# A change to a kernel

A Trainium2 kernel in Tile. Each change is traced through the code before it is run; then its result is given, and at the end why.

## The inputs

From the reference program:

~~~python
D_MODEL = 1024
BATCH = 1
SEQ = 1024
DEPTH = 2
MEM_LEN = 256
HEAD_DIM = 64
ROPE_THETA = 10000.0
NORM_EPS = 1e-6
BLOCK = 128
SWA_HEADS = 8
SWA_KV_HEADS = 2
SWA_WINDOW = 128
MLA_HEADS = 8
MLA_Q_RANK = 384
MLA_KV_RANK = 256
MLA_NOPE_DIM = 64
MLA_ROPE_DIM = 32
MLA_V_DIM = 64
A_Q = SWA_HEADS * HEAD_DIM
A_KV = SWA_KV_HEADS * HEAD_DIM
EVEN_IN = A_Q + 2 * A_KV + MLA_Q_RANK + MLA_KV_RANK + MLA_ROPE_DIM
EVEN_SPLITS = [A_Q, A_Q + A_KV, A_Q + 2 * A_KV, A_Q + 2 * A_KV + MLA_Q_RANK,
               A_Q + 2 * A_KV + MLA_Q_RANK + MLA_KV_RANK]
EVEN_OUT = SWA_HEADS * HEAD_DIM + MLA_HEADS * MLA_V_DIM
DIL_HEADS = D_MODEL // HEAD_DIM
DIL_PATTERNS = ((128, 1), (512, 4), (2048, 16))
X_HEADS = 4
X_HEAD_DIM = 128
FFN_HIDDEN = -(-8 * D_MODEL // (3 * 256)) * 256
kernel_name = 'hybrid_swa_mla_dilated_block'
~~~

The reference program's inputs, by name, type and shape:

~~~text
x: float32 [1, 1024, 1024]
mem: float32 [1, 256, 1024]
positions: int32 [1, 1024]
l0_mix_norm: float32 [1024]
l0_w_in: float32 [1024, 1440]
l0_sinks: float32 [8]
l0_q_norm: float32 [384]
l0_w_uq: float32 [384, 768]
l0_kv_norm: float32 [256]
l0_w_ukv: float32 [256, 1024]
l0_w_out: float32 [1024, 1024]
l0_x_norm: float32 [1024]
l0_mem_norm: float32 [1024]
l0_w_xq: float32 [1024, 512]
l0_w_xkv: float32 [1024, 1024]
l0_w_xo: float32 [512, 1024]
l0_ffn_norm: float32 [1024]
l0_w_gate: float32 [1024, 2816]
l0_w_up: float32 [1024, 2816]
l0_w_down: float32 [2816, 1024]
l1_mix_norm: float32 [1024]
l1_w_qkv: float32 [1024, 3072]
l1_w_out: float32 [1024, 1024]
l1_x_norm: float32 [1024]
l1_mem_norm: float32 [1024]
l1_w_xq: float32 [1024, 512]
l1_w_xkv: float32 [1024, 1024]
l1_w_xo: float32 [512, 1024]
l1_ffn_norm: float32 [1024]
l1_w_gate: float32 [1024, 2816]
l1_w_up: float32 [1024, 2816]
l1_w_down: float32 [2816, 1024]
final_norm: float32 [1024]
~~~

## The kernel

This version passes the check below. Parts that the changes do not touch are left out, as marked.

~~~python
import math
from contextlib import ExitStack
import numpy as np
import concourse.bass as bass
import concourse.tile as tile
from concourse import mybir
F32 = mybir.dt.float32
F32R = mybir.dt.float32r
I32 = mybir.dt.int32
AF = mybir.ActivationFunctionType
ALU = mybir.AluOpType
AX = mybir.AxisListType
PSUM = bass.MemoryType.PSUM
DRAM = bass.MemoryType.DRAM
P = 128
S = 1024
D = 1024
# ... lines 18 to 22 left out
MEM = 256
SC64 = 64.0 ** -0.5
SC96 = 96.0 ** -0.5
# ... lines 26 to 37 stand in the diff
    i = np.arange(P)[:, None]
    ident = np.eye(P, dtype=np.float32)
    j = np.arange(S)[None, :]
    d = (S - P) + i - j
    mult = ((d >= 0) & (d <= 128)).astype(np.int64)
# ... lines 43 to 51 left out
    inv = np.stack([np.tile(f64, 4), np.tile(f32, 8), 1 - 2 * odd, odd], 1).astype(np.float32)
# ... lines 53 to 64 left out
class Carve:
    def __init__(self, tiles):
        self.left = [[t, 0] for t in tiles]
# ... lines 68 to 74 left out
class Ring:
    def __init__(self, items):
        self.items, self.i = items, 0
    def next(self):
# ... lines 79 to 88 stand in the diff
class Until:
    def __init__(self, cond):
        self.cond = cond
class Builder:
    def __init__(self, tc, I, out):
        self.tc, self.nc, self.I, self.out = tc, tc.nc, I, out
        self.es = ExitStack()
        self.done = set()
        self.stores = []
    def pool(self, es, name, bufs, **k):
        return es.enter_context(self.tc.tile_pool(name=name, bufs=bufs, **k))
    def move(self, dst, src):
        self.nc.sync.dma_start(dst.bitcast(F32), src.bitcast(F32))
    def lo(self, out, x, h, eng="pool"):
        e = self.nc.gpsimd if eng == "pool" else self.nc.vector
        e.tensor_sub(out, x, h.bitcast(F32))
# ... lines 105 to 109 left out
    def xtile(self, name):
        t = self.big(name, F32)
        return [t[:, i * D:(i + 1) * D] for i in range(4)]
    def a4w(self):
        return self.A4.tile([P, 1024], F32R, tag="a4", name="a4")
    def a4(self):
        t = self.a4w()
# ... lines 117 to 163 stand in the diff
            for j, (a, b) in enumerate(((sh, mh), (sh, ml), (sl, mh))):
                self.nc.tensor.matmul(ps, a, b, start=(3 * i + j == 0), stop=(3 * i + j == n - 1))
            yield 3 * ps.shape[-1] / 512
    def g_projA(self, ps, wt, acts):
        return self.g_mm3(ps, [(wt[0][:, k], wt[1][:, k], a[0], a[1]) for k, a in enumerate(acts)])
# ... lines 169 to 178 left out
        us = iter(us)
        u = next(us)
        wt = u[0]()
# ... lines 182 to 188 left out
    def later(self, f):
        self.flush()
        self.stores.append(f)
# ... lines 192 to 245 left out
    def bcast(self, pool, src, n, tag):
        t = pool.tile([P, n], F32, tag=tag, name=tag)
        self.nc.sync.dma_start(t, bass.AP(tensor=src.tensor, offset=src.offset, ap=[[0, P], [1, n]]))
        return t
    def gain(self, name):
# ... lines 251 to 265 stand in the diff
        ss = self.st.tile([P, 4], F32, tag="ss", name="ss")
        for i, x in enumerate(xs):
            self.nc.scalar.activation(self.scratch(), x, AF.Square, accum_out=ss[:, i:i + 1])
        r = self.rstd(ss[:, :len(xs)], len(xs), D)
# ... lines 270 to 272 left out
    def g_turn(self, s, xn, dst):
        for k0 in (0, 4):
            ps = s.ps()
            v = ps.rearrange("p (k t) -> p k t", t=P)
            for k in range(4):
                self.nc.tensor.transpose(v[:, k, :], xn[:, (k0 + k) * P:(k0 + k + 1) * P], self.ident)
            h, l = dst(k0)
            self.split_ps(h, l, v)
            yield 2
    def g_norm_T(self, s, xs, g, dst, gap0=0, gap=0, one=False):
        nc = self.nc
        r = None if one else (yield from self.g_rms(xs))
        prev = None
        for i, x in enumerate(xs):
            if one:
                f = yield from self.g_rms([x])
            else:
                f = r[:, i:i + 1]
            xn = self.scratch()
            nc.vector.scalar_tensor_tensor(xn, x, f, g, op0=ALU.mult, op1=ALU.mult)
            if prev is None:
                yield Gap(gap0)
            else:
                yield from self.g_turn(s, prev[1], lambda k0: dst(k0, prev[0]))
                yield Gap(gap)
            prev = (i, xn)
        yield from self.g_turn(s, prev[1], lambda k0: dst(k0, prev[0]))
        yield Gap(gap)
    def new_acts(self, name):
        h, l = self.big(name + "h"), self.big(name + "l")
        a = [(h[:, k * 512:(k + 1) * 512], l[:, k * 512:(k + 1) * 512]) for k in range(8)]
        hv, lv = (t.rearrange("p (k t) -> p k t", t=512) for t in (h, l))
        def dst(k0, i):
            c = slice(i * P, (i + 1) * P)
            return hv[:, k0:k0 + 4, c], lv[:, k0:k0 + 4, c]
        return a, dst
    def tables(self):
# ... lines 310 to 315 stand in the diff
        nc.sync.dma_start(pi[:, 0:256], bass.AP(tensor=pos.tensor, offset=pos.offset, ap=[[256, 4], [0, 32], [1, 256]]))
# ... lines 317 to 348 stand in the diff
            nc.sync.dma_start(tabs[r0:r0 + 32, :].rearrange("r (q t) -> q r t", t=256), t[:, 0:256])
        for r0, t in ((64, co), (80, a)):
            nc.sync.dma_start(tabs[r0:r0 + 16, :].rearrange("r (q t) -> q r t", t=128), t[:, 256:384])
    def tab_rows(self, t, r0, n, hf):
# ... lines 353 to 363 stand in the diff
        nc.vector.tensor_add(t, t, sw)
        return t
# ... lines 366 to 374 stand in the diff
        self.lo(l, t, h, "dve")
        put(hl.rearrange("p (j t) -> p j t", j=2))
    def to_pair(self, d, pr, ts):
        return lambda t: self.later(lambda: self.move(d[pr, :, :, ts], t))
    def store_v(self, ps, hl, dst, n, f=None):
# ... lines 380 to 385 left out
        else:
            self.nc.scalar.activation(v[:, :, 0], x, AF.Copy, scale=f)
            self.nc.vector.scalar_tensor_tensor(v[:, :, 1], x, f, v[:, :, 0].bitcast(F32), op0=ALU.mult, op1=ALU.subtract)
        self.later(lambda: self.move(dst.rearrange("h p d -> p h d"), t[:, :n * P].rearrange("p (h d) -> p h d", d=P)))
    def memory_units(self, l, s):
        nc, I = self.nc, self.I
# ... lines 392 to 420 stand in the diff
            h, lo = self.a4()
            n = ps.shape[-1]
            self.split_ps(h[:, :n], lo[:, :n], ps)
            def put():
                self.move(mkv[:, c:c + n], h[:, :n])
                self.move(mkv[:, c + 1024:c + 1024 + n], lo[:, :n])
            self.later(put)
        pss = []
# ... lines 429 to 457 left out
    def g_accum(self, s, acts, w, r0, x, after=None, outer="n"):
        def rows(nh):
            return self.wcols(s, w, nh * 512, 512, r0 // P, 2)
# ... lines 461 to 478 left out
    def g_ffn(self, l, acts, x, s, after=None):
        nc, I = self.nc, self.I
        wg, wu, wd = (I[f"l{l}_{n}"] for n in ("w_gate", "w_up", "w_down"))
        done = {}
        def gate_up(m):
# ... lines 484 to 493 left out
            h, lo = self.a4()
# ... lines 495 to 498 left out
        for m in range(0, MT, 2):
            main = self.chain(gate_up(m), gate_up(m + 1))
            if prev is None:
                yield from main
            else:
                yield from self.g_weave(main, self.g_accum(s, [done[prev], done[prev + 1]], wd, prev * P, x), 0.55, LEAD)
# ... lines 505 to 525 stand in the diff
        self.move(v, src)
        return v
    def g_scores(self, s, m, hf, qb, forms, bias, scale, probs):
        nc, st = self.nc, self.st
# ... lines 530 to 540 left out
        b0 = 512 * (hf + 1) - nk
# ... lines 542 to 557 left out
    def pair(self, m, name="ph"):
        return m.ph.next(), m.pl.next()
    def g_values(self, s, m, g, probs, vf, ot):
# ... lines 561 to 583 left out
        for kb in range(0, 2 * g + 2, 2):
            wait.append(turn(kb))
# ... lines 586 to 613 left out
        for i, (_, row0) in enumerate(heads):
# ... lines 615 to 634 left out
        W = 512 * (hf + 1)
# ... lines 636 to 638 left out
        m.kf, m.vf = ring(2, W), ring(2, W)
# ... lines 640 to 648 left out
    def g_rest(self, l, hf, x, xsrc, out):
        nc, I, st, s = self.nc, self.I, self.st, self.S
        ts = slice(hf * 512, (hf + 1) * 512)
        if x is None:
            x = self.xtile("x")
            for tb in range(4):
                nc.sync.dma_start(x[tb], xsrc[hf * 512 + tb * P:hf * 512 + (tb + 1) * P, :])
        def out_proj():
# ... lines 657 to 669 stand in the diff
        g = self.gain(f"l{l}_x_norm")
        hx, dst = self.new_acts("hx")
        yield from self.g_norm_T(s, x, g, dst, 35, 8)
        with ExitStack() as es:
            q = self.pool(es, f"xq{l}{hf}", 1).tile([P, 4, 2, 512], F32R, name="xq")
# ... lines 675 to 682 left out
            for i in range(4):
                self.move(kv[:, i * 1024:(i + 1) * 1024], self.mkv[l][:, i * 1024:(i + 1) * 1024])
            kh, kl = (kv[:, i * 1024:(i + 1) * 1024].rearrange("p (h k) -> p h k", k=MEM) for i in range(2))
            vh, vl = (kv[:, 2048 + i * 1024:3072 + i * 1024].rearrange("p (b d) -> p b d", d=512) for i in range(2))
            c = Carve([self.big("xa", F32)])
# ... lines 688 to 694 stand in the diff
                ls = st.tile([P, 4], F32, tag="l4", name="l4")
                p = pr.next()
                for i0 in (0, 2):
# ... lines 698 to 703 left out
                    for i in range(2):
                        j = i0 + i
                        nc.scalar.activation(p[:, j, :], t[:, i], AF.Exp, bias=nb[:, j:j + 1], scale=SC128,
                                             accum_out=ls[:, j:j + 1])
# ... lines 708 to 741 left out
        a, dst = self.new_acts("hf")
        yield from self.g_norm_T(s, x, g, dst, 35, 8)
        out += [a, x]
    def proj0_units(self, hf, tab, s, given, mem=None):
        nc, I = self.nc, self.I
        w = I["l0_w_in"]
        ts = slice(hf * 512, (hf + 1) * 512)
        C64, S64, C16, S16 = (tab[:, i * 512:(i + 1) * 512] for i in range(4))
# ... lines 750 to 752 left out
        def stage():
            turn[0] += 1
            t = room[turn[0] % 3]
            return self.a4w() if t is None else t
        def none():
            return None
# ... lines 759 to 772 stand in the diff
                ps = s.ps()
                yield from self.g_projA(ps, wt, given[0])
                gain = self.glat[:, gcol + len(raws):gcol + len(raws) + 1]
                h, l = self.a4()
                nc.scalar.activation(h, ps, AF.Copy, scale=gain)
# ... lines 778 to 785 left out
                raws.append((h, l))
            def norm(_):
                yield Gap(6)
# ... lines 789 to 799 stand in the diff
                nc.vector.tensor_mul(t.rearrange("p (b q) -> p b q", q=P), self.ident[:, None, :].to_broadcast([P, 4, P]),
                                     f[0][:, :, None].to_broadcast([P, 4, P]))
                f[1] = t
            def spread(_):
                ps = s.ps()
                nc.tensor.matmul(ps, self.ones, f[1], start=True, stop=True)
# ... lines 806 to 815 stand in the diff
            nc.scalar.activation(hl[:, 0:512], t, AF.Copy)
            self.lo(hl[:, 512:1024], t, hl[:, 0:512], "dve")
            put(hl.rearrange("p (j t) -> p j t", j=2))
        def va(wt):
# ... lines 820 to 831 left out
            nc.scalar.activation(o[:, :, :, 0], x, AF.Copy)
            self.lo(o[:, :, :, 1], x, o[:, :, :, 0], "dve")
            def put():
                for h in range(2):
# ... lines 836 to 908 stand in the diff
        if mem is not None:
            yield next(mem)
        yield self.mark("swa", hf, 0)
        yield from lkv
        yield qa[2]
        yield nkv
# ... lines 915 to 926 stand in the diff
        ts = slice(hf * 512, (hf + 1) * 512)
        b0 = 3 * hf
        nb = 4 + hf
        with ExitStack() as es:
# ... lines 931 to 935 left out
            pr = Ring([c.take(1024).rearrange("p (h k) -> p h k", k=256) for _ in range(2)])
# ... lines 937 to 939 left out
            m.kf = Ring([ext.tile([P, 640], F32R, name="kf")])
            m.vf = Ring([ext.tile([P, 640], F32R, name=f"vf{i}") for i in range(2)])
            m.ph = Ring([ext.tile([P, 512], F32R, name=f"ph{i}") for i in range(2)])
            m.pl = Ring([ext.tile([P, 512], F32R, name=f"pl{i}") for i in range(2)])
# ... lines 944 to 956 stand in the diff
                nk = (b - b0 - k0 + 1) * P
                k0 *= P
                qc = slice((b % 4) * P, (b % 4) * P + P)
                nm = st.tile([P, 4], F32, tag="nm4", name="nm4")
# ... lines 961 to 1016 left out
    def g_mla(self, hf):
        nc, I, s = self.nc, self.I, self.S
        ts = slice(hf * 512, (hf + 1) * 512)
        with ExitStack() as es:
            ext = self.pool(es, f"ml{hf}", 1)
            m = self.att_mem(hf, ext, True)
            W = 512 * (hf + 1)
            KR = ext.tile([P, W], F32R, name="KR")
            self.move(KR, self.krd[:, 0:W])
# ... lines 1026 to 1033 stand in the diff
                        for j in range(4):
                            r = 64 * a + 16 * j
                            self.move(qr[r:r + 16], v[a, j // 2])
                    vf = self.form_v(m, self.vd[8 + hd][:, 0:W // P, :], W // P)
                    return [(q[0], kf), (q[1], kf), (qr, KR)], vf
                return f
            yield from self.g_heads(s, m, hf, [(head(hd), 512 + 64 * hd) for hd in range(8)], m.bias, SC96)
    def g_proj1(self, hf, acts):
        nc, I, s = self.nc, self.I, self.S
        w = I["l1_w_qkv"]
        ts = slice(hf * 512, (hf + 1) * 512)
        with ExitStack() as es:
            T = self.pool(es, f"p1{hf}", 4)
            HL = self.pool(es, f"p1h{hf}", 2)
            def tmp():
                return T.tile([P, 512], F32, tag="t", name="t")
            def wide():
                return HL.tile([P, 1024], F32R, tag="hl", name="hl")
            tab = self.big("tab", F32)
            C = self.tab_rows(tab[:, 0:512], 0, 32, hf)
            Sn = self.tab_rows(tab[:, 512:1024], 32, 32, hf)
# ... lines 1055 to 1061 stand in the diff
                def f(wt):
                    if k == 0:
                        pss[:] = [s.ps() for _ in range(4)]
                    for tb in range(4):
# ... lines 1066 to 1080 left out
    def g_att1(self, hf):
        nc, s = self.nc, self.S
        ts = slice(hf * 512, (hf + 1) * 512)
        W = 512 * (hf + 1)
        with ExitStack() as es:
            ext = self.pool(es, f"at1{hf}", 1)
            m = self.att_mem(hf, ext, False)
# ... lines 1088 to 1095 stand in the diff
    def build(self):
        nc, I = self.nc, self.I
        es = self.es
# ... lines 1099 to 1118 stand in the diff
        self.qrd = dram.tile([2, P, 2, S], F32R, name="qrd")
        self.krd = dram.tile([P, S], F32R, name="krd")
        self.tabs = dram.tile([96, S], F32, name="tabs")
        self.mkv = [dram.tile([P, 4096], F32R, name=f"mkv{l}") for l in range(2)]
        x_in = I["x"].rearrange("b s d -> (b s) d")
        if True:
            self.body(const, x_in, xd)
        es.close()
# ... lines 1127 to 1140 stand in the diff
        nc.sync.dma_start(self.glat[:, 3:5], I["l0_kv_norm"].rearrange("(k p) -> p k", p=P))
# ... lines 1142 to 1149 stand in the diff
            c = slice(tb * P, (tb + 1) * P)
            self.run(self.g_mm3(ps, [(a[0][:, c], a[1][:, c], wh[:, k], wl[:, k]) for k, a in enumerate(hA)]))
            self.store_v(ps, self.a4w, self.vd[0:2, :, tb, :], 2)
        self.tables()
        tab = self.big("tab", F32)
        def tabs(tab, hf):
            for i, (r0, n) in enumerate(((0, 32), (32, 32), (64, 16), (80, 16))):
                self.tab_rows(tab[:, i * 512:(i + 1) * 512], r0, n, hf)
        tabs(tab, 0)
        hB = []
# ... lines 1160 to 1172 stand in the diff
        def dense():
            m0 = self.memory_units(0, D_)
            yield from self.proj0_units(0, tab, D_, [hA], m0)
# ... lines 1176 to 1191 left out
        fA, xA = nxt
# ... lines 1193 to 1201 left out
        fB, xB = nxt
# ... lines 1203 to 1215 left out
        fA, xA = nxt
        nxt = []
        seg(self.g_ffn(1, fA, xA, D_), layer1(1, xB, nxt), R4)
        fB, xB = nxt
        gf = self.gain("final_norm")
        def final(hf, x, tb):
            r = yield from self.g_rms([x[tb]])
            y = self.scratch()
# ... lines 1224 to 1229 stand in the diff
    from concourse.bass_utils import run_bass_kernel_spmd
    nc = bacc.Bacc("TRN2", target_bir_lowering=False, num_devices=1)
    arrays = {}
    I = {}
    given = {k: np.ascontiguousarray(v) for k, v in inputs.items()}
    given.update(host_constants())
    for k, a in given.items():
        arrays["in_" + k] = a
        I[k] = nc.dram_tensor("in_" + k, a.shape, mybir.dt.from_np(a.dtype), kind="ExternalInput").ap()
# ... lines 1239 to 1243 left out
~~~

## The check

Each version is built for the chip and then run in the instruction-level simulator with its race detector on. The run must end, and the outputs must be finite and agree with the reference within bounds. A version can fail by a data race, a semaphore race, a deadlock, NaN or inf, wrong values, a read of memory that it has not written, or a refusal by the build. The simulator fills memory that was never written with NaN and refuses most reads of bytes that still belong to an earlier tile. Tile gives a tile its slot at its first write; tiles of one tag take their slots in the order in which the code first writes them, while other ready work may be reordered; a deadlock over slots is found when the kernel is built.

## Change 1, to the kernel above

~~~diff
--- before.py
+++ after.py
@@ -26,12 +26,13 @@
 SC128 = 128.0 ** -0.5
 DENSE = 0.1
 LEAD = 3
-NXN, NW = 2, 3
+NXN, NG, NRS, NRD, NSS, NSD = 2, 1, 2, 2, 2, 3
 MIX, AHEAD, GAPV = -1, 2, 1
 GAPS = 2
 TCK = dict(schedule_with_timeline_sim=True)
 GSWA = 0
 GMEM = 0
+POOLTAB = 0
 HP = 0
 R0, R1, R2, R3, R4 = 1, 1.2, 2, 1.6, 1.2
 def host_constants():
@@ -79,10 +80,15 @@
         self.i += 1
         return self.items[(self.i - 1) % len(self.items)]
 class Stream:
-    def __init__(self, psum, tag, slots):
-        self.psum, self.tag, self.slots = psum, tag, slots
+    def __init__(self, psum, tag, raws, slots):
+        self.psum, self.tag, self.raws, self.slots = psum, tag, raws, slots
     def ps(self):
         return self.psum.tile([P, 512], F32, tag=self.tag, name=self.tag)
+    def raw(self):
+        return self.raws.next().tile([P, 1024], F32, tag="wr", name="wr")
+    def slot(self):
+        pool = self.slots.next()
+        return [pool.tile([P, 1024], F32R, tag=t, name=t) for t in ("wh", "wl")]
 class Gap:
     def __init__(self, n):
         self.n = n
@@ -117,47 +123,25 @@
         return t[:, 0:512], t[:, 512:1024]
     def t2(self):
         return self.T2.tile([P, 512], F32, tag="t2", name="t2")
-    def wslot(self, s, dims):
-        n = int(np.prod(dims))
-        raw = self.W.tile([P, 1024], F32, tag="wr", name="wr")
-        h = s.slots.tile([P, 1024], F32R, tag="wh", name="wh")
-        l = s.slots.tile([P, 1024], F32R, tag="wl", name="wl")
-        def v(t):
-            a = t[:, :n]
-            if len(dims) == 2:
-                return a.rearrange("p (a b) -> p a b", b=dims[1])
-            if len(dims) == 3:
-                return a.rearrange("p (a b c) -> p a b c", b=dims[1], c=dims[2])
-            return a
-        return raw[:, :n], h[:, :n], l[:, :n], v
-    def wload(self, s, src, dims):
-        raw, h, l, v = self.wslot(s, dims)
-        if len(dims) == 3:
-            for k in range(dims[0]):
-                self.nc.sync.dma_start(v(raw)[:, k], src[:, k])
-        else:
-            self.nc.sync.dma_start(v(raw), src)
+    def split_in(self, s, h, l, srcs, eng="pool"):
+        raw = s.raw()
+        for at, src in srcs:
+            self.nc.sync.dma_start(at(raw), src)
+        raw = raw[:, :h.shape[-1]]
         self.nc.scalar.activation(h, raw, AF.Copy)
-        self.lo(l, raw, h)
-        return v(h), v(l)
+        self.lo(l, raw, h, eng)
+    def wheads(self, s, w, hs, dims):
+        kt, nh, n = dims
+        h, l = (t[:, :kt * nh * n] for t in s.slot())
+        self.split_in(s, h, l, [
+            (lambda raw, k=k: raw[:, k * nh * n:(k + 1) * nh * n].rearrange("p (h c) -> p h c", c=n), w[k][:, hs])
+            for k in range(kt)])
+        return [t.rearrange("p (k n) -> p k n", k=kt) for t in (h, l)]
     def wcols(self, s, w, c0, n=P, k0=0, kt=8):
-        return self.wload(s, w[k0 * P:(k0 + kt) * P, c0:c0 + n].rearrange("(k p) n -> p k n", p=P), [kt, n])
-    def worder(self, s, srcs, kt, nh, nf):
-        raw, h, l, _ = self.wslot(s, [kt * 2 * nh * nf])
-        rk = raw.rearrange("p (k c) -> p k c", k=kt)
-        for k, src in srcs:
-            if k is None:
-                self.nc.sync.dma_start(rk, src)
-            else:
-                self.nc.sync.dma_start(rk[:, k].rearrange("p (h c) -> p h c", h=nh), src)
-        rv = raw.rearrange("p (k h x f) -> p k h x f", h=nh, x=2, f=nf)
-        hv, lv = (t.rearrange("p (k x h f) -> p k x h f", h=nh, x=2, f=nf) for t in (h, l))
-        for x in range(2):
-            self.nc.scalar.activation(hv[:, :, x], rv[:, :, :, x], AF.Copy)
-            self.lo(lv[:, :, x], rv[:, :, :, x], hv[:, :, x])
-        return tuple(t.rearrange("p (k n) -> p k n", k=kt) for t in (h, l))
-    def wrot(self, s, w, c0):
-        return self.worder(s, [(None, w[:, c0:c0 + P].rearrange("(k p) n -> p k n", p=P))], 8, 2, 32)
+        h, l = (t[:, :kt * n] for t in s.slot())
+        self.split_in(s, h, l, [(lambda raw: raw[:, :kt * n].rearrange("p (k n) -> p k n", n=n),
+                                 w[k0 * P:(k0 + kt) * P, c0:c0 + n].rearrange("(k p) n -> p k n", p=P))])
+        return [t.rearrange("p (k n) -> p k n", n=n) for t in (h, l)]
     def g_mm3(self, ps, ops):
         n = 3 * len(ops)
         for i, (sh, sl, mh, ml) in enumerate(ops):
@@ -251,15 +235,14 @@
         return self.bcast(self.G, self.I[name], D, "g")
     def rstd(self, ss, k, n):
         nc, st = self.nc, self.st
-        v, s, r, t, o = (st.tile([P, 4], F32, tag="r" + c, name="r" + c)[:, :k] for c in "vsrto")
+        v, g, a, r = (st.tile([P, 4], F32, tag="r" + c, name="r" + c)[:, :k] for c in "vgar")
         nc.vector.tensor_scalar(v, ss, 1.0 / n, EPS, op0=ALU.mult, op1=ALU.add)
-        nc.scalar.activation(s, v, AF.Sqrt)
-        nc.vector.reciprocal(r, s)
-        nc.vector.tensor_mul(t, r, r)
-        nc.vector.tensor_mul(t, t, v)
-        nc.vector.tensor_scalar(t, t, -0.5, 1.5, op0=ALU.mult, op1=ALU.add)
-        nc.vector.tensor_mul(o, r, t)
-        return o
+        nc.vector.tensor_scalar(g.bitcast(I32), v.bitcast(I32), -0.5, 1597463007.0, op0=ALU.mult, op1=ALU.add)
+        for y, z in ((g, r), (r, g), (g, r)):
+            nc.vector.scalar_tensor_tensor(a, y, -0.5, y, op0=ALU.mult, op1=ALU.mult)
+            nc.vector.tensor_mul(a, a, v)
+            nc.vector.scalar_tensor_tensor(z, a, 1.5, y, op0=ALU.add, op1=ALU.mult)
+        return r
     def scratch(self):
         return self.XN.tile([P, D], F32, tag="xn", name="xn")
     def g_rms(self, xs, gap=0):
@@ -310,6 +293,7 @@
         nc, I = self.nc, self.I
         pos = I["positions"]
         tabs = self.tabs
+        e = nc.gpsimd if POOLTAB else nc.vector
         N = 384
         c = Carve([self.big("tabc", F32)])
         pi = c.take(N).bitcast(I32)
@@ -317,32 +301,32 @@
         nc.sync.dma_start(pi[:, 256:384], bass.AP(tensor=pos.tensor, offset=pos.offset, ap=[[128, 8], [0, 16], [1, 128]]))
         inv = self.cinv
         pf, a, k, lw, co = (c.take(N) for _ in range(5))
-        nc.vector.tensor_copy(pf, pi)
-        nc.vector.tensor_scalar(a[:, 0:256], pf[:, 0:256], inv[:, 0:1], None, op0=ALU.mult)
-        nc.vector.tensor_scalar(a[:, 256:384], pf[:, 256:384], inv[:, 1:2], None, op0=ALU.mult)
-        nc.vector.memset(lw, 0.0)
+        e.tensor_copy(pf, pi)
+        e.tensor_scalar(a[:, 0:256], pf[:, 0:256], inv[:, 0:1], None, op0=ALU.mult)
+        e.tensor_scalar(a[:, 256:384], pf[:, 256:384], inv[:, 1:2], None, op0=ALU.mult)
+        e.memset(lw, 0.0)
         M = 1.5 * 2.0 ** 23
         tau = 2.0 * math.pi
         def rounded(unit):
-            nc.vector.tensor_scalar(k, a, 1.0 / unit, M, op0=ALU.mult, op1=ALU.add)
-            nc.vector.tensor_scalar(k, k, -M, None, op0=ALU.add)
+            e.tensor_scalar(k, a, 1.0 / unit, M, op0=ALU.mult, op1=ALU.add)
+            e.tensor_scalar(k, k, -M, None, op0=ALU.add)
         def less(dst, c):
-            nc.vector.scalar_tensor_tensor(dst, k, -c, dst, op0=ALU.mult, op1=ALU.add)
+            e.scalar_tensor_tensor(dst, k, -c, dst, op0=ALU.mult, op1=ALU.add)
         for scale, lsbs in ((2.0 ** 18, (9, -3)), (2.0 ** 9, (0, -12)), (1.0, (-9, -21))):
             cs = pieces(tau * scale, lsbs)
             rounded(tau * scale)
             less(a, cs[0])
             less(a, cs[1])
             less(lw, cs[2])
-        nc.vector.tensor_add(a, a, lw)
+        e.tensor_add(a, a, lw)
         cs = pieces(tau, (-9, -21))
         rounded(tau)
         for x in cs:
             less(a, x)
         PI = float(np.nextafter(np.float32(math.pi), np.float32(0)))
-        nc.vector.tensor_scalar(a, a, PI, -PI, op0=ALU.min, op1=ALU.max)
-        nc.vector.scalar_tensor_tensor(co, a, -1.0, a, op0=ALU.mult, op1=ALU.max)
-        nc.vector.tensor_scalar(co, co, -1.0, math.pi / 2, op0=ALU.mult, op1=ALU.add)
+        e.tensor_scalar(a, a, PI, -PI, op0=ALU.min, op1=ALU.max)
+        e.scalar_tensor_tensor(co, a, -1.0, a, op0=ALU.mult, op1=ALU.max)
+        e.tensor_scalar(co, co, -1.0, math.pi / 2, op0=ALU.mult, op1=ALU.add)
         nc.scalar.activation(co, co, AF.Sin)
         nc.scalar.activation(a, a, AF.Sin)
         for r0, t in ((0, co), (32, a)):
@@ -353,11 +337,12 @@
         x = self.tabs[r0:r0 + n, hf * 512:(hf + 1) * 512]
         self.nc.sync.dma_start(t, x[None].to_broadcast([P // n, n, 512]))
         return t
-    def rotated(self, ps, C, Sn, tmp):
+    def rotated(self, ps, C, Sn, tmp, n):
         nc = self.nc
         sw = tmp()
-        nc.scalar.activation(sw[0:64], ps[64:128], AF.Copy, scale=-1.0)
-        nc.scalar.activation(sw[64:128], ps[0:64], AF.Copy)
+        for r in range(0, P, 2 * n):
+            nc.scalar.activation(sw[r:r + n], ps[r + n:r + 2 * n], AF.Copy, scale=-1.0)
+            nc.scalar.activation(sw[r + n:r + 2 * n], ps[r:r + n], AF.Copy)
         t = tmp()
         nc.vector.tensor_mul(t, ps, C)
         nc.vector.tensor_mul(sw, sw, Sn)
@@ -366,9 +351,9 @@
     def g_roped(self, s, wt, acts, C, Sn, tmp, wide, put):
         ps = s.ps()
         yield from self.g_projA(ps, wt, acts)
-        self.rope_out(ps, C, Sn, tmp, wide, put)
-    def rope_out(self, ps, C, Sn, tmp, wide, put):
-        t = self.rotated(ps, C, Sn, tmp)
+        self.rope_out(ps, C, Sn, tmp, wide, put, 32)
+    def rope_out(self, ps, C, Sn, tmp, wide, put, n):
+        t = self.rotated(ps, C, Sn, tmp, n)
         hl = wide()
         h, l = hl[:, 0:512], hl[:, 512:1024]
         self.nc.scalar.activation(h, t, AF.Copy)
@@ -392,29 +377,28 @@
         ma = []
         xn = []
         def load():
-            xs = []
             for b in range(2):
-                x = self.W.tile([P, D], F32, tag="wr", name="mx")
-                nc.sync.dma_start(x, I["mem"][0, b * P:(b + 1) * P, :])
-                xs.append(x)
-            return xs, self.gain(f"l{l}_mem_norm")
-        def prep(given):
-            xs, g = given
-            xn[:] = [self.A4.tile([P, D], F32, tag="a4", name="mxn") for b in range(2)]
+                xn.append(self.A4.tile([P, D], F32, tag="a4", name="mxn"))
+                nc.sync.dma_start(xn[b], I["mem"][0, b * P:(b + 1) * P, :])
+            return self.gain(f"l{l}_mem_norm")
+        def prep(g):
             if l == 0:
                 ss = self.st.tile([P, 4], F32, tag="ss", name="ss")
-                for b in range(2):
-                    nc.scalar.activation(xn[b], xs[b], AF.Square, accum_out=ss[:, b:b + 1])
+                for i in range(4):
+                    nc.scalar.activation(self.t2(), xn[i // 2][:, i % 2 * 512:i % 2 * 512 + 512], AF.Square,
+                                         accum_out=ss[:, i:i + 1])
+                nc.vector.tensor_add(ss[:, 0:2], ss.rearrange("p (b h) -> p h b", h=2)[:, 0],
+                                     ss.rearrange("p (b h) -> p h b", h=2)[:, 1])
                 nc.vector.tensor_copy(self.rmem, self.rstd(ss[:, 0:2], 2, D))
             for b in range(2):
-                nc.vector.scalar_tensor_tensor(xn[b], xs[b], self.rmem[:, b:b + 1], g, op0=ALU.mult, op1=ALU.mult)
+                nc.vector.scalar_tensor_tensor(xn[b], xn[b], self.rmem[:, b:b + 1], g, op0=ALU.mult, op1=ALU.mult)
             return iter(())
         def norm(_):
             m = self.big("mem")
             mv = [t.rearrange("p (k t) -> p k t", t=MEM) for t in (m[:, 0:2048], m[:, 2048:4096])]
             ma[:] = [(mv[0][:, k], mv[1][:, k]) for k in range(8)]
             for b in range(2):
-                yield from self.g_turn(s, xn[b], lambda k0: tuple(t[:, k0:k0 + 4, b * P:(b + 1) * P] for t in mv))
+                yield from self.g_turn(s if l else self.S, xn[b], lambda k0: tuple(t[:, k0:k0 + 4, b * P:(b + 1) * P] for t in mv))
         w = I[f"l{l}_w_xkv"]
         mkv = self.mkv[l]
         def save(ps, c):
@@ -505,21 +489,17 @@
             prev = m
         yield Gap(0)
         yield from self.g_accum(s, [done[prev], done[prev + 1]], wd, prev * P, x, after, "t")
-    def head(self, d, hd, roped, ts):
-        v = d[hd // 2, :, :, ts]
-        if roped:
-            return v.rearrange("(x h f) j t -> h x f j t", x=2, h=2)[hd % 2]
-        return v.rearrange("(h x f) j t -> h x f j t", x=2, h=2)[hd % 2]
+    @staticmethod
+    def head(d, hd, ts):
+        return d[hd // 2, hd % 2 * 64:hd % 2 * 64 + 64, :, ts]
     def form_k(self, m, src, n):
         k = m.kf.next()[:, :n]
-        for j in range(2):
-            self.move(k[64 * j:64 * j + 64], src[:, :, j])
+        self.move(k, src.rearrange("d j t -> j d t"))
         return k
     def form_q(self, m, src):
         q = m.qh.next(), m.ql.next()
         for j in range(2):
-            for r in range(2):
-                self.move(q[j][64 * r:64 * r + 64], src[:, :, j])
+            self.move(q[j], src[:, j][None].to_broadcast([2, 64, 512]))
         return q
     def form_v(self, m, src, nb):
         v = m.vf.next()[:, :nb * P].rearrange("p (b d) -> p b d", d=P)
@@ -657,13 +637,10 @@
             with ExitStack() as es:
                 o = self.pool(es, f"op{l}{hf}", 2)
                 for c in range(4):
-                    raw = self.W.tile([P, 1024], F32, tag="wr", name="oraw")
-                    nc.sync.dma_start(raw.rearrange("p (k t) -> p k t", t=512),
-                                      self.OTd[c * 256:(c + 1) * 256, ts].rearrange("(k p) t -> p k t", p=P))
                     h = o.tile([P, 1024], F32R, tag="oh", name="oh")
                     lo = o.tile([P, 1024], F32R, tag="ol", name="ol")
-                    nc.scalar.activation(h, raw, AF.Copy)
-                    self.lo(lo, raw, h, "dve")
+                    self.split_in(s, h, lo, [(lambda raw: raw.rearrange("p (k t) -> p k t", t=512),
+                                              self.OTd[c * 256:(c + 1) * 256, ts].rearrange("(k p) t -> p k t", p=P))], "dve")
                     yield from self.g_accum(s, [(h[:, j * 512:(j + 1) * 512], lo[:, j * 512:(j + 1) * 512])
                                                 for j in range(2)], I[f"l{l}_w_out"], c * 256, x)
         yield from self.scaled(out_proj(), DENSE)
@@ -688,7 +665,7 @@
             pr = Ring([c.take(1024).rearrange("p (i k) -> p i k", k=MEM) for _ in range(2)])
             m = Mem()
             m.ph, m.pl = (Ring([t[:, 0:512], t[:, 512:1024]]) for t in (
-                s.slots.tile([P, 1024], F32R, tag=n, name=n) for n in ("wh", "wl")))
+                s.slot()))
             def scores(h):
                 nm = st.tile([P, 4], F32, tag="nm4", name="nm4")
                 nb = st.tile([P, 4], F32, tag="nb4", name="nb4")
@@ -759,14 +736,7 @@
         def cols(c0):
             return lambda: self.wcols(s, w, c0)
         def rot(c0):
-            return lambda: self.wrot(s, w, c0)
-        def rows(x, k, n, views):
-            raw, h, l, _ = self.wslot(s, [n])
-            nc.sync.dma_start(raw, x[k * P:(k + 1) * P, :])
-            for (f, y), (_, z) in zip(views(raw, h), views(raw, l)):
-                nc.scalar.activation(y, f, AF.Copy)
-                self.lo(z, f, y)
-            return h, l
+            return lambda: self.wcols(s, w, c0)
         def latent(c0, n, gcol, raws):
             sq = []
             def part(wt):
@@ -789,11 +759,10 @@
                 tot = s.ps()
                 nc.tensor.matmul(tot, self.ones, sq[0], start=True, stop=True)
                 yield 4
-                t = self.t2()
                 ss = self.st.tile([P, 4], F32, tag="ss", name="ss")
                 for tb in range(4):
                     c = slice(tb * P, (tb + 1) * P)
-                    nc.vector.tensor_tensor_reduce(t[:, c], tot[:, c], self.ident, 1.0, 0.0, ALU.mult, ALU.add,
+                    nc.vector.tensor_tensor_reduce(tot[:, c], tot[:, c], self.ident, 1.0, 0.0, ALU.mult, ALU.add,
                                                    accum_out=ss[:, tb:tb + 1])
                 f[0] = self.rstd(ss, 4, n * P)
                 t = self.t2()
@@ -806,10 +775,10 @@
                 yield 4
                 nc.scalar.activation(R, ps, AF.Copy)
             return [(cols(c0 + i * P), part) for i in range(n)], (none, norm), (none, spread)
-        def plain(wts, lat, c0, put):
+        def plain(wt, lat, c0, put):
             c = slice(c0, c0 + P)
             ps = s.ps()
-            yield from self.g_mm3(ps, [(x[0][:, c], x[1][:, c], y[0], y[1]) for x, y in zip(wts, lat)])
+            yield from self.g_mm3(ps, [(wt[0][:, k, c], wt[1][:, k, c]) + y for k, y in enumerate(lat)])
             t = self.t2()
             nc.vector.tensor_mul(t, ps, R)
             hl = stage()
@@ -836,73 +805,71 @@
                     self.move(self.vd[h][:, 4 * hf:4 * hf + 4, :], o[:, :, h].rearrange("p b j d -> p b (j d)"))
             self.later(put)
         def kr_weights():
-            raw, h, l, _ = self.wslot(s, [1024])
-            rk = raw[:, 0:256].rearrange("p (k c) -> p k c", k=8)
-            nc.sync.dma_start(rk, w[:, 1408:1440].rearrange("(k p) n -> p k n", p=P))
+            raw = self.t2()[:, 0:256].rearrange("p (k c) -> p k c", k=8)
+            h, l = s.slot()
+            nc.sync.dma_start(raw, w[:, 1408:1440].rearrange("(k p) n -> p k n", p=P))
             hv, lv = (t.rearrange("p (k x r f) -> p k x r f", x=2, r=4, f=16) for t in (h, l))
             for x in range(2):
-                src = rk[:, :, None, 16 * x:16 * x + 16].to_broadcast([P, 8, 4, 16])
+                src = raw[:, :, None, 16 * x:16 * x + 16].to_broadcast([P, 8, 4, 16])
                 nc.scalar.activation(hv[:, :, x], src, AF.Copy)
                 self.lo(lv[:, :, x], src, hv[:, :, x])
             return tuple(t.rearrange("p (k n) -> p k n", k=8) for t in (h, l))
         def rope_key(wt):
             ps = s.ps()
             yield from self.g_projA(ps, wt, given[0])
-            t = self.rotated(ps, C16, S16, self.t2)
+            t = self.rotated(ps, C16, S16, self.t2, 64)
             kh, kr = self.a4()
             nc.scalar.activation(kh, t, AF.Copy)
             u = self.t2()
             nc.vector.tensor_scalar(u, kh.bitcast(F32), self.cinv[:, 2:3], None, op0=ALU.mult)
             nc.vector.scalar_tensor_tensor(kr, t, self.cinv[:, 3:4], u, op0=ALU.mult, op1=ALU.add)
             self.later(lambda: self.move(self.krd[:, ts], kr))
-        def roped(put):
-            return lambda wt: self.g_roped(s, wt, given[0], C64, S64, self.t2, self.a4w, put)
-        def kv_rows(k):
-            return rows(I["l0_w_ukv"], k, 1024, lambda a, b: [(
-                a.rearrange("p (h c d) -> p c h d", c=2, d=64), b.rearrange("p (c h d) -> p c h d", c=2, d=64))])
-        def q_rows(k):
-            def order(a, b):
-                a = a.rearrange("p (h c) -> p h c", c=96)
-                v = [(a[:, :, 0:64], b[:, 0:512].rearrange("p (h c) -> p h c", c=64))]
-                for x in range(2):
-                    v.append((a[:, :, 64 + 16 * x:80 + 16 * x].rearrange("p (j h) f -> p j h f", j=2),
-                              b[:, 512:768].rearrange("p (j x h f) -> p x j h f", j=2, x=2, h=4)[:, x]))
-                return v
-            return rows(I["l0_w_uq"], k, 768, order)
+        def roped(put, on=s):
+            return lambda wt: self.g_roped(on, wt, given[0], C64, S64, self.t2, self.a4w, put)
         ckv, cq = [], []
         f = [None, None]
-        def from_kv(wkv):
+        wkv = I["l0_w_ukv"].rearrange("(k p) (h c) -> k p h c", p=P, c=128)
+        wq = I["l0_w_uq"].rearrange("(k p) (h c) -> k p h c", p=P, c=96)
+        def k_nope(wt):
             for pr in range(4):
-                yield from plain(wkv, ckv, pr * P, self.to_pair(self.kd, 4 + pr, ts))
+                yield from plain(wt, ckv, pr * P, self.to_pair(self.kd, 4 + pr, ts))
+        def v_latent(wt):
             for tb in range(4):
                 ps = s.ps()
                 c = slice(tb * P, (tb + 1) * P)
-                yield from self.g_mm3(ps, [(x[0][:, c], x[1][:, c], y[0][:, 512:1024], y[1][:, 512:1024])
-                                           for x, y in zip(ckv, wkv)])
+                yield from self.g_mm3(ps, [(x[0][:, c], x[1][:, c], wt[0][:, k], wt[1][:, k]) for k, x in enumerate(ckv)])
                 self.store_v(ps, stage, self.vd[8:16, :, 4 * hf + tb, :], 8, f[0][:, tb:tb + 1])
-        def from_q(wq):
+        def q_nope(h0):
+            def use(wt):
+                for pr in range(2):
+                    yield from plain(wt, cq, pr * P, self.to_pair(self.qd, 4 + h0 // 2 + pr, ts))
+            return (lambda: self.wheads(s, wq[:, :, :, 0:64], slice(h0, h0 + 4), (3, 4, 64))), use
+        def q_rope_weights():
+            raw = s.raw()
+            h, l = (t[:, :768] for t in s.slot())
+            for k in range(3):
+                nc.sync.dma_start(raw[:, k * 256:(k + 1) * 256].rearrange("p (h c) -> p h c", c=32), wq[k][:, :, 64:96])
+            rv = raw[:, :768].rearrange("p (j h x f) -> p j h x f", h=4, x=2, f=16)
+            hv, lv = (t.rearrange("p (j x h f) -> p j x h f", x=2, h=4, f=16) for t in (h, l))
+            for x in range(2):
+                nc.scalar.activation(hv[:, :, x], rv[:, :, :, x], AF.Copy)
+                self.lo(lv[:, :, x], rv[:, :, :, x], hv[:, :, x])
+            return [t.rearrange("p (k n) -> p k n", k=3) for t in (h, l)]
+        def q_rope(wt):
             for t in (C16, S16):
                 nc.vector.tensor_mul(t, t, R)
-            for pr in range(4):
-                yield from plain(wq, cq, pr * P, self.to_pair(self.qd, 4 + pr, ts))
             for j in range(2):
-                c = slice(512 + j * P, 512 + (j + 1) * P)
+                c = slice(j * P, (j + 1) * P)
                 ps = s.ps()
-                yield from self.g_mm3(ps, [(x[0][:, c], x[1][:, c], y[0], y[1]) for x, y in zip(wq, cq)])
-                self.rope_out(ps, C16, S16, self.t2, stage, self.to_pair(self.qrd, j, ts))
-        def put_qa(pr):
-            v = self.qa[2 * pr:2 * pr + 2, :, ts].rearrange("h (j x f) t -> j x h f t", j=2, x=2)
-            def put(t):
-                for j in range(2):
-                    for x in range(2):
-                        self.move(v[j, x], t[64 * x:64 * x + 64, j])
-            return lambda t: self.later(lambda: put(t))
+                yield from self.g_mm3(ps, [(wt[0][:, k, c], wt[1][:, k, c]) + y for k, y in enumerate(cq)])
+                self.rope_out(ps, C16, S16, self.t2, stage, self.to_pair(self.qrd, j, ts), 64)
         lkv, nkv, skv = latent(1152, 2, 3, ckv)
         lq, nq, sq = latent(768, 3, 0, cq)
-        qa = [(rot(pr * P), roped(put_qa(pr))) for pr in range(4)]
+        first = s if mem is None else self.S
+        qa = [(rot(pr * P), roped(self.to_pair(self.qd, pr, ts), first if pr < 2 else s)) for pr in range(4)]
         if mem is None:
             yield cols(640), va
-        yield rot(512), roped(self.to_pair(self.kd, 0, ts))
+        yield rot(512), roped(self.to_pair(self.kd, 0, ts), first)
         if mem is not None:
             yield next(mem)
         yield from qa[0:2]
@@ -915,12 +882,15 @@
         yield qa[3]
         yield skv
         yield self.mark("swa", hf, 1)
-        yield (lambda: [kv_rows(k) for k in range(2)]), from_kv
+        yield (lambda: self.wheads(s, wkv[:, :, :, 0:64], slice(0, 8), (2, 8, 64))), k_nope
+        yield (lambda: self.wheads(s, wkv[:, :, :, 64:128], slice(0, 8), (2, 8, 64))), v_latent
         yield from lq
         yield nq
         yield kr_weights, rope_key
         yield sq
-        yield (lambda: [q_rows(k) for k in range(3)]), from_q
+        yield q_nope(0)
+        yield q_nope(4)
+        yield q_rope_weights, q_rope
         yield self.mark("mla", hf)
     def g_swa(self, hf):
         nc, I, st, s = self.nc, self.I, self.st, self.S
@@ -944,13 +914,13 @@
             nc.sync.dma_start(bias, I["c_swa"])
             sink, nsink = self.sink, self.nsink
             def forms(gq):
-                kf = self.form_k(m, self.head(self.kd, gq, True, slice(b0 * P, (b0 + nb) * P)), nb * P)
+                kf = self.form_k(m, self.head(self.kd, gq, slice(b0 * P, (b0 + nb) * P)), nb * P)
                 vf = self.form_v(m, self.vd[gq][:, b0:b0 + nb, :], nb)
                 qq = q.next()
                 for j in range(2):
+                    src = self.qd[2 * gq:2 * gq + 2, :, j, ts].rearrange("a p t -> (a p) t")
                     for r in range(2):
-                        self.move(qq[j][64 * r:64 * r + 64],
-                                  self.qa[4 * gq:4 * gq + 4, 64 * j:64 * j + 64, ts].rearrange("h p t -> p h t"))
+                        self.move(qq[j][64 * r:64 * r + 64], src.rearrange("(h p) t -> p h t", p=64))
                 return kf, vf, *qq
             def scores(gq, b, kf, vf, qh, ql):
                 k0 = max(0, b - 1) - b0
@@ -1026,8 +996,8 @@
             nc.sync.dma_start(m.bias, I["c_mla"][:, S - W:])
             def head(hd):
                 def f():
-                    kf = self.form_k(m, self.head(self.kd, 8 + hd, False, slice(0, W)), W)
-                    q = self.form_q(m, self.head(self.qd, 8 + hd, False, ts))
+                    kf = self.form_k(m, self.head(self.kd, 8 + hd, slice(0, W)), W)
+                    q = self.form_q(m, self.head(self.qd, 8 + hd, ts))
                     qr = m.qr.next()
                     v = self.qrd[hd // 4, :, :, ts].rearrange("(x h f) j t -> h x j f t", x=2, h=4)[hd % 4]
                     for a in range(2):
@@ -1055,7 +1025,7 @@
             us = []
             for pr in range(8):
                 for c0, d in ((D, self.kd), (0, self.qd)):
-                    us.append((lambda c=c0 + pr * P: self.wrot(s, w, c),
+                    us.append((lambda c=c0 + pr * P: self.wcols(s, w, c),
                                lambda wt, put=self.to_pair(d, pr, ts): self.g_roped(s, wt, acts, C, Sn, tmp, wide, put)))
             pss = []
             def value(vh, k):
@@ -1088,8 +1058,8 @@
             nc.sync.dma_start(m.bias, self.I["c_dil"][:, S - W:])
             def head(hd):
                 def f():
-                    kf = self.form_k(m, self.head(self.kd, hd, True, slice(0, W)), W)
-                    q = self.form_q(m, self.head(self.qd, hd, True, ts))
+                    kf = self.form_k(m, self.head(self.kd, hd, slice(0, W)), W)
+                    q = self.form_q(m, self.head(self.qd, hd, ts))
                     return [(x, kf) for x in q], self.form_v(m, self.vd[hd][:, 0:W // P, :], W // P)
                 return f
             yield from self.g_heads(s, m, hf, [(head(hd), 64 * hd) for hd in range(16)], m.bias, SC64)
@@ -1099,20 +1069,18 @@
         dram = self.pool(es, "dram", 1, space=DRAM)
         const = self.pool(es, "const", 1)
         self.st = self.pool(es, "st", 4)
-        self.G = self.pool(es, "gains", 2)
+        self.G = self.pool(es, "gains", NG)
         self.XN = self.pool(es, "xn", NXN)
-        self.W = self.pool(es, "W", NW)
         self.A4 = self.pool(es, "a4", 4)
         self.T2 = self.pool(es, "t2", 4)
         self.B16 = self.pool(es, "b16", 6)
-        slots = self.pool(es, "ws", 5)
-        self.S = Stream(self.pool(es, "pss", 5, space=PSUM), "s", slots)
-        self.D = Stream(self.pool(es, "psd", 3, space=PSUM), "d", slots)
+        self.S = Stream(self.pool(es, "pss", 5, space=PSUM), "s", Ring([self.pool(es, "wrs", NRS)]),
+                        Ring([self.pool(es, "wss", NSS)]))
+        self.D = Stream(self.pool(es, "psd", 3, space=PSUM), "d", Ring([self.pool(es, "wrd", NRD)]),
+                        Ring([self.pool(es, "wsd", NSD)]))
         self.ident = const.tile([P, P], F32, name="ident")
-        nc.sync.dma_start(self.ident, I["c_ident"])
         self.OTd = dram.tile([D, S], F32, name="OTd")
         xd = dram.tile([S, D], F32, name="xd")
-        self.qa = dram.tile([8, P, S], F32R, name="qa")
         self.qd = dram.tile([8, P, 2, S], F32R, name="qd")
         self.kd = dram.tile([8, P, 2, S], F32R, name="kd")
         self.vd = dram.tile([16, P, NB, P], F32R, name="vd")
@@ -1127,14 +1095,18 @@
     def body(self, const, x_in, xd):
         nc, I = self.nc, self.I
         S_, D_ = self.S, self.D
+        self.ones = const.tile([P, P], F32, name="ones")
+        nc.vector.memset(self.ones, 1.0)
+        g = self.gain("l0_mix_norm")
         xA = self.xtile("xA")
-        for tb in range(4):
+        nc.sync.dma_start(xA[0], x_in[0:P, :])
+        nc.sync.dma_start(self.ident, I["c_ident"])
+        hA, dst = self.new_acts("hA")
+        wh, wl = self.wcols(D_, I["l0_w_in"], 640)
+        for tb in range(1, 4):
             nc.sync.dma_start(xA[tb], x_in[tb * P:(tb + 1) * P, :])
-        g = self.gain("l0_mix_norm")
         self.cinv = const.tile([P, 4], F32, name="cinv")
         nc.sync.dma_start(self.cinv, I["c_inv"])
-        self.ones = const.tile([P, P], F32, name="ones")
-        nc.vector.memset(self.ones, 1.0)
         self.rmem = const.tile([P, 2], F32, name="rmem")
         self.glat = const.tile([P, 5], F32, name="glat")
         nc.sync.dma_start(self.glat[:, 0:3], I["l0_q_norm"].rearrange("(k p) -> p k", p=P))
@@ -1142,8 +1114,6 @@
         self.sink = self.bcast(const, I["l0_sinks"], 8, "sink")
         self.nsink = const.tile([P, 8], F32, name="nsink")
         nc.vector.tensor_scalar(self.nsink, self.sink, -1.0, None, op0=ALU.mult)
-        hA, dst = self.new_acts("hA")
-        wh, wl = self.wcols(D_, I["l0_w_in"], 640)
         for tb in range(4):
             self.run(self.g_norm_T(S_, [xA[tb]], g, lambda k0, i, tb=tb: dst(k0, tb)))
             ps = D_.ps()[:, :P]
@@ -1160,13 +1130,10 @@
         def norm_b():
             gB = self.gain("l0_mix_norm")
             h, dst = self.new_acts("hB")
-            for t0 in (4, 6):
-                xs = []
-                for tb in (t0, t0 + 1):
-                    x = self.W.tile([P, D], F32, tag="wr", name="xb")
-                    nc.sync.dma_start(x, x_in[tb * P:(tb + 1) * P, :])
-                    xs.append(x)
-                yield from self.g_norm_T(S_, xs, gB, lambda k0, i, t0=t0: dst(k0, t0 - 4 + i), 20, 8)
+            xB = self.xtile("xB")
+            for tb in range(4):
+                nc.sync.dma_start(xB[tb], x_in[512 + tb * P:512 + (tb + 1) * P, :])
+            yield from self.g_norm_T(S_, xB, gB, dst, 20, 8)
             hB.append(h)
         def wait(_):
             yield Until(lambda: hB)
@@ -1224,6 +1191,8 @@
             nc.vector.scalar_tensor_tensor(y, x[tb], r, gf, op0=ALU.mult, op1=ALU.mult)
             nc.sync.dma_start(self.out[0, hf * 512 + tb * P:hf * 512 + (tb + 1) * P, :], y)
         self.run(*[final(0, xA, tb) for tb in range(4)])
+        D_.slots = Ring(D_.slots.items + S_.slots.items)
+        D_.raws = Ring(D_.raws.items + S_.raws.items)
         self.run(self.g_ffn(1, fB, xB, D_, lambda tb: final(1, xB, tb)))
 def kernel(**inputs):
     import concourse.bacc as bacc
~~~

### Trace

1. Hunks in order.
- Constants: NXN stays 2, NG=1; NRS, NRD, NSS, NSD = 2, 2, 2, 3.
- Stream: per-stream raw and slot rings, tags "wr", "wh", "wl".
- `split_in`, `wheads`, `wcols` replace `wslot`, `wload`, `worder`, `wrot`.
- `rstd`: bit seed plus Newton steps, tags rv, rg, ra, rr.
- `tables`: engine alias `e`, with POOLTAB=0.
- `rotated`, `rope_out`: block height `n`.
- `memory_units`: mem rows go into "a4"; the turn uses the S PSUM for layer 0.
- `head`, `form_k`, `form_q`: natural row order, fewer DMAs.
- `out_proj` through `split_in`; cross attention takes `s.slot()`.
- `proj0_units`: weights by head, q of the window attention into `qd`, reduction output in `tot`.
- `forms`, MLA and layer 1 heads follow the new order.
- `build`: new pools, `qa` gone. `body`: load order, `norm_b` with `xB`. Tail: D's rings take in S's pools.

2. Space per partition. Before: W 3×4 KiB = 12, ws 5×(4+4) = 40, gains 2×4 = 8; 60 KiB. After: gains 4, wrs 8, wrd 8, wss 2×8 = 16, wsd 3×8 = 24; 60 KiB. `st` loses one tag. `xB` uses `xtile`, hence `big`, an existing pool. Equal totals, so space closes.

3. `rstd`. Is the seed correct when VectorE computes in fp32? `tensor_scalar(g.bitcast(I32), v.bitcast(I32), -0.5, 1597463007.0, ...)` converts the integer, as the Trainium skill states for integer operands, exact only below 2^24. For v=1: 1065353216×(-0.5)+1597463007 = 1064786399, and rounding moves it by at most tens of units, so y≈0.966. Each step forms a = -0.5y², a·v, then (a+1.5)·y. Errors go about 3.4e-2, 1.7e-3, 4e-6, then fp32 noise. The order (g,r),(r,g),(g,r) ends in r, which is returned. Every input is written before it is read.

4. Row order for rope. Old weights were permuted to (x h f); now `rot` loads natural columns, (h x f), 64 rows per head. `rotated` with n=32 runs r=0 and r=64: sw[0:32] = -ps[32:64], sw[32:64] = ps[0:32], then the same at 64. Starts 0, 32, 64, 96 cover all 128 rows. `tab_rows(..., 32)` repeats the table every 32 rows, so row p has frequency p mod 32, as needed. The 16-wide case keeps (x h f) and passes n=64, so range(0,128,128) runs once, which is the old code. `rope_key` also passes 64.

5. Consumers. `head` takes rows hd%2*64 to +64 of pair hd//2. Window keys: rot(512) stores pair 0, heads 0 and 1. MLA `k_nope` stores pairs 4..7, read at 8+hd, so (8+7)//2 = 7. `q_nope(0)` stores 4, 5; `q_nope(4)` stores 4+2+0 and 4+2+1 = 6, 7. Window queries store pairs 0..3; `forms` for gq=1 reads pairs 2..3, and "(h p) t -> p h t" with p=64 gives heads 4..7. The merge "a p t -> (a p) t" is sound, as the step of a (128·2·S) is 128 times that of p (2·S).

6. Do the DMA shapes agree? `form_k` moves [2,64,n] from DRAM into [128,n]; row 64j+d receives src[d,j]. The unchanged `dma_start(t, x[None].to_broadcast([P // n, n, 512]))` pairs shapes in the same way with a partition-leading SBUF side. `form_q` gives rows d and 64+d the same data, as the old two moves did. No SBUF side steps partitions in a later dim.

7. New weight loads. `wheads` (2,8,64): two DMAs fill columns 0..511 and 512..1023, and the slice by h.shape[-1]=1024 reads exactly those. (3,4,64): three DMAs of 256 columns fill 768, all that is read. `q_rope_weights`: 3×256 columns; "p (j h x f)" gives j=6, and h, x, f reorder to (x h f), so per k there are two 128-column groups, matching slice j*128. `plain` concatenates `(wt[0][:, k, c], wt[1][:, k, c]) + y`, tuple plus the appended tuple `(h, l)`. `kr_weights` uses 256 columns of a t2 tile, all written by its DMA.

8. `tensor_tensor_reduce(tot[:, c], tot[:, c], self.ident, ...)`: PSUM output fp32, one PSUM tensor input and one SBUF input, which the Trainium skill's PSUM page permits for VectorE. In and out coincide element by element and the four slices are disjoint, so each sum is intact.

9. Memory norm. `load` fills two a4 tiles by DMA. Four squares go to t2 with ss[:, 0..3]; then ss[:,0:2] receives columns {0,2} plus {1,3}. Does the overlap spoil it? Element 0 reads 0, 1 and writes 0; element 1 reads 2, 3 and writes 1. No element reads a column written earlier in the instruction. The scale is in place, element by element. `rmem` is written in layer 0 before layer 1 reads it.

10. Slots of "a4", four. The mxn tiles hold two from load to the turn, across at most the key unit and qa[0:2], which take one a4w each and release on their stores. Those stores need no mem data, so no cycle.

11. Gains with one slot. Could a later gain be needed for an earlier one's release? The mem gain is read by `prep`, in an instruction that takes xn and rmem beside it. `gB` is read by `norm_b`, whose turns need S PSUM and hB slots. A cycle would need gB written before the mem gain while hB waits for "mem" to leave the b16 pool. The mem unit is the second in `proj0_units(0, ...)`, so its gain is requested near the start; the placement of `norm_b` is in lines left out. In the printed order each gain's readers need no later gain. This stays a possibility only.

12. b16, six slots. After the tables xA and tabc are free; hAh, hAl, tab and mem hold four; xB, hBh and hBl ask for three more, seven in all. The last waits until one of hA, tab or mem is released; their readers belong to the dense projection, and no printed reader needs hB (only `Until(lambda: hB)` in `wait`, used in lines left out). A wait, not a cycle, on what is printed.

13. Weight slots. S has two; `m.ph, m.pl` take one through `s.slot()` in cross attention and leave one for weights. Each weight unit printed needs one pair, so one suffices to progress. D has three, enough for units taken in order. The tail `Ring(D_.slots.items + S_.slots.items)` alternates pools, and each pool waits for its own releases.

14. Ordering. `roped(..., first)` only takes PSUM from S. `qd` pairs 0..3 are rewritten in layer 1 after the window reads; `qd` is a pool tile, so Tile orders the accesses. `ident`, `ones`, `cinv` and `glat` are loaded before their first reads in code.

15. Ranking. No printed line gives a certain fault. The weakest point is slot pressure, NG=1 together with seven b16 claims, hence a deadlock whose deciding emission order is partly left out. The riskiest new access is the natural-order key and query read, closed by `for r in range(0, P, 2 * n)` agreeing with `hd % 2 * 64`. The forecast is that the version passes, with deadlock as the main alternative.

Verdict before the run: it passes the check (chance of passing: 75 in 100).

### Result

The version passed the check.

## Why change 1 passed

A near version was refused by the build:

~~~text
AssertionError: tensor_scalar on nc.gpsimd: op0=pow and op1=bypass must each be one of bypass, add, subtract, mult, max, min, is_equal, is_gt, is_ge, is_le, is_lt, the Pool engine's TENSOR_SCALAR op set (neuron-cc: NCC_IXCG966 "Instruction engine check failed (Pool)"; a bit-vector op pair is a Vector-engine-only form there, NCC_IBIR766). not_equal and the bit-vector ops run on nc.vector.tensor_scalar; divide, pow, mod and abs_max on neither engine's tensor_scalar
  line 148, in run: for _ in g:
  line 259, in g_norm_T: r = None if one else (yield from self.g_rms(xs))
  line 244, in g_rms: r = self.rstd(ss[:, :len(xs)], len(xs), D)
[cut]
~~~

From that version to this one (the hunks that bear on the fault; 10 others are left out):

~~~diff
--- before.py
+++ after.py
@@ -228,12 +236,12 @@
     def rstd(self, ss, k, n):
         nc, st = self.nc, self.st
-        v, r, t, o = (st.tile([P, 4], F32, tag="r" + c, name="r" + c)[:, :k] for c in "vrto")
+        v, g, a, r = (st.tile([P, 4], F32, tag="r" + c, name="r" + c)[:, :k] for c in "vgar")
         nc.vector.tensor_scalar(v, ss, 1.0 / n, EPS, op0=ALU.mult, op1=ALU.add)
-        nc.gpsimd.tensor_scalar(r, v, -0.5, None, op0=ALU.pow)
-        nc.vector.tensor_mul(t, r, r)
-        nc.vector.tensor_mul(t, t, v)
-        nc.vector.tensor_scalar(t, t, -0.5, 1.5, op0=ALU.mult, op1=ALU.add)
-        nc.vector.tensor_mul(o, r, t)
-        return o
+        nc.vector.tensor_scalar(g.bitcast(I32), v.bitcast(I32), -0.5, 1597463007.0, op0=ALU.mult, op1=ALU.add)
+        for y, z in ((g, r), (r, g), (g, r)):
+            nc.vector.scalar_tensor_tensor(a, y, -0.5, y, op0=ALU.mult, op1=ALU.mult)
+            nc.vector.tensor_mul(a, a, v)
+            nc.vector.scalar_tensor_tensor(z, a, 1.5, y, op0=ALU.add, op1=ALU.mult)
+        return r
     def scratch(self):
         return self.XN.tile([P, D], F32, tag="xn", name="xn")
~~~

The likeliest place to break was `rstd`, which every norm uses and which no longer takes its root from an `AF.Sqrt` activation. The near version sought that root on Pool with `nc.gpsimd.tensor_scalar(r, v, -0.5, None, op0=ALU.pow)`. The message states the rule: Pool's tensor_scalar accepts a listed op set without pow, and pow is on neither engine's tensor_scalar. The build stopped there, through `g_norm_T`, `g_rms` and `rstd`.

This version replaces the line by `nc.vector.tensor_scalar(g.bitcast(I32), v.bitcast(I32), -0.5, 1597463007.0, op0=ALU.mult, op1=ALU.add)`, which needs only mult and add. The Vector engine computes in fp32, so the integer bits are rounded, but only a rough seed is needed. The three rounds over `((g, r), (r, g), (g, r))` then multiply and add on Vector alone and finish in `r`, the tile returned. For v = 1 the seed is about 0.966, and the rounds bring the error to about 1.7e-3, 4e-6 and then fp32 rounding.

The other Pool route stays shut: `POOLTAB = 0` makes `e` the Vector engine in `tables`, and `lo` on Pool is only a `tensor_sub`. The refusal came while the kernel was being built, so it tests none of the near version's later slots or values.

On a chip. No chip run of this version is shown, and a pass in the simulator leaves that open.

The trace in hindsight. Step 3 decided it: the seed and the three rounds are legal on Vector and precise enough. It checked the arithmetic without naming the allowed op set, which the message supplies for Pool.

Step 12 counts rightly on the printed lines: hAh, hAl, tab and mem are four, `m = self.big("mem")` being one, and xB, hBh and hBl make seven. Its "After the tables xA and tabc are free" fits them too, as the printed readers of the first xA are the norms before `self.tables()`, but a later reader in the lines left out cannot be excluded.

Steps 11 to 13 therefore rested partly on left-out lines. The pass settles their deadlock doubt for this build, NG = 1 and the shared pools included.

To carry over. When a root or power is moved off the activation engine, check each ALU op against the set its engine's tensor_scalar accepts, then follow a replacement seed through every refinement round to the tile returned.
